# A change to a kernel

A Trainium2 kernel in Tile. Each change is traced through the code before it is run; then its result is given, and at the end why.

## The inputs

From the reference program:

~~~python
D_MODEL = 2048
BATCH = 1
SEQ = 128
DEPTH = 1
DEC_BATCH = 1
DEC_SEQ = 512
PAST_LEN = 128
GRID_W = 64
MIX_W = D_MODEL
GROUP_W = MIX_W // 4
POOL_WINDOWS = (2, 4, 8, 16)
POOL_CH = GROUP_W // len(POOL_WINDOWS)
LRU_W = GROUP_W
LRU_BLOCKS = 8
LRU_BLOCK_W = LRU_W // LRU_BLOCKS
LRU_CONV = 4
LRU_C = 8.0
CM_W = GROUP_W
CM_CONV = 31
NA_HEADS = 8
NA_HEAD_DIM = GROUP_W // NA_HEADS
NA_KH = 8
NA_KW = 16
Q_BLOCK = 128
D_FF = ((8 * D_MODEL // 3 + 255) // 256) * 256
N_MOD = 6
P_POOL = 0
P_LRU_X = P_POOL + GROUP_W
P_LRU_G = P_LRU_X + LRU_W
P_CM = P_LRU_G + LRU_W
P_QKV = P_CM + 2 * CM_W
D_IN = P_QKV + 3 * GROUP_W
EPS = 1e-6
NEG_INF = -1e30
kernel_name = 'hybrid_pool_lru_conv_natten_prefix_step'
~~~

The reference program's inputs, by name, type and shape:

~~~text
x_prompt: float32 [1, 128, 2048]
x_sample: float32 [1, 512, 2048]
cache_k: float32 [1, 1, 128, 8, 64]
cache_v: float32 [1, 1, 128, 8, 64]
state_lru: float32 [1, 1, 2, 512]
c: float32 [1, 2048]
c_ctx: float32 [2048]
w_ada: float32 [1, 2048, 12288]
b_ada: float32 [1, 12288]
g_pre_mix: float32 [1, 2048]
g_post_mix: float32 [1, 2048]
g_pre_ffn: float32 [1, 2048]
g_post_ffn: float32 [1, 2048]
w_in: float32 [1, 2048, 4096]
pool_w: float32 [1, 4, 128, 128]
pool_scale: float32 [1, 512]
lru_conv_w: float32 [1, 4, 512]
lru_conv_b: float32 [1, 512]
lru_gate_w: float32 [1, 2, 2, 8, 64, 64]
lru_gate_b: float32 [1, 2, 2, 512]
lru_lambda: float32 [1, 2, 512]
cm_dw_w: float32 [1, 31, 512]
cm_dw_b: float32 [1, 512]
cm_ln_g: float32 [1, 512]
cm_ln_b: float32 [1, 512]
cm_pw_w: float32 [1, 512, 512]
cm_pw_b: float32 [1, 512]
na_rpb: float32 [1, 8, 15, 31]
w_out: float32 [1, 2048, 2048]
ffn_w1: float32 [1, 2048, 5632]
ffn_w3: float32 [1, 2048, 5632]
ffn_w2: float32 [1, 5632, 2048]
~~~

## The kernel

This version passes the check below. Parts that the changes do not touch are left out, as marked.

~~~python
from contextlib import ExitStack
import concourse.bass as bass
import concourse.tile as tile
from concourse import mybir
from concourse._compat import with_exitstack
F32 = mybir.dt.float32
F32R = mybir.dt.float32r
AF = mybir.ActivationFunctionType
ALU = mybir.AluOpType
AX = mybir.AxisListType
P = 128
D = 2048
TP = 128
TS = 512
T = TP + TS
NT = T // P
KD = D // P
KH = 4
NFF = 44
TH = T // 2
KP = KD // 2
CHUNKS = (8, 8, 8, 8, 8, 4)
NC = len(CHUNKS)
XA = 384
# ... lines 25 to 29 left out
V_DWW, V_DWB, V_LNG, V_LNB, V_PWB, V_BADA = 88, 212, 216, 220, 224, 228
NV = 228 + 96
def f32(ap):
    return ap.bitcast(F32)
class Stream:
    def __init__(self, nc, pools, part_pools):
        self.nc, self.pools, self.part_pools = nc, pools, part_pools
# ... lines 37 to 41 left out
        self.raw, self.parts = {}, {}
    def add(self, src, dims, split, where="raw"):
# ... lines 44 to 59 left out
    def load(self):
        while self.loaded < len(self.items):
            src, dims, split, where = self.items[self.loaded]
            pool, most = self.pools[where]
            if self.out[where] >= most:
                return
            t = pool().tile([P, 1024], F32, tag="raw", name=f"raw{self.loaded}")
# ... lines 67 to 70 left out
    def cut_ahead(self, upto):
        while self.cut <= upto and self.cut < len(self.pieces):
            j, half = self.pieces[self.cut]
            if j >= self.loaded:
                return
            src, dims, split, where = self.items[j]
            if split:
# ... lines 78 to 83 left out
                t = self.raw[j][:, half * n:half * n + n]
                hi = pool.tile([P, 512], F32R, tag="hi", name=f"hi{self.cut}")
                lo = pool.tile([P, 512], F32R, tag="lo", name=f"lo{self.cut}")
                self.nc.scalar.copy(hi[:, 0:n], t)
                self.nc.vector.tensor_tensor(out=lo[:, 0:n], in0=t, in1=f32(hi[:, 0:n]), op=ALU.subtract)
                self.parts[self.cut] = (hi, lo, i)
                self.part_out[i] += 1
                if half:
                    self.raw.pop(j)
                    self.out[where] -= 1
            self.cut += 1
    def take(self, hold=0):
        i = self.at
        for j in [j for j in self.parts if j < i - hold]:
            self.part_out[self.parts.pop(j)[2]] -= 1
        for j in [j for j in self.raw if not self.items[j][2] and j < self.pieces[i][0]]:
            self.raw.pop(j)
            self.out[self.items[j][3]] -= 1
        self.load()
        self.cut_ahead(i)
        self.load()
        self.cut_ahead(i + self.ahead)
        self.load()
        self.at += 1
        j, half = self.pieces[i]
        src, dims, split, where = self.items[j]
        if split:
            hi, lo, _ = self.parts[i]
            d = (dims[0] // 2,) + tuple(dims[1:])
            return self.view(hi, d), self.view(lo, d)
        return self.view(self.raw[j], dims)
@with_exitstack
def backbone(ctx: ExitStack, tc: tile.TileContext, a, outs):
    nc = tc.nc
    y_all, o_k, o_v, o_st = outs
    pool = lambda name, bufs=1, **kw: ctx.enter_context(tc.tile_pool(name=name, bufs=bufs, **kw))
    const = pool("const")
    smallp = pool("smallp")
    wctx = ExitStack()
# ... lines 123 to 131 stand in the diff
        return ps.tile([P, 512], F32, tag="b", name=name)
    def mm(out, lhsT, rhs, start, stop):
        nc.tensor.matmul(out=out, lhsT=lhsT, rhs=rhs, start=start, stop=stop)
    vec = const.tile([P, NV], F32, name="vec")
    cst = const.tile([P, P + 96], F32, name="cst")
    ident = cst[:, 0:P]
    ones = const.tile([P, 1], F32, name="ones")
    eps = const.tile([P, 1], F32, name="eps")
    cs = const.tile([P, KD, 32], F32, name="cs")
    S1 = const.tile([P, KD, 2], F32, name="S1")
    H1 = const.tile([P, KD, 2], F32, name="H1")
    S2 = const.tile([P, KD, 2], F32, name="S2")
    H2 = const.tile([P, KD, 2], F32, name="H2")
    gm1 = const.tile([P, 512], F32, name="gm1")
    gm2 = const.tile([P, 512], F32, name="gm2")
    lc = const.tile([P, 2, 8], F32, name="lc")
# ... lines 148 to 158 stand in the diff
        return c.enter_context(tc.tile_pool(name=name, bufs=bufs, **kw)), c
    def small(name):
        return smallp.tile([P, 1], F32, tag="r", name=name, bufs=12)
    def rsqrt_steps(r, v, t):
        nc.scalar.activation(out=r, in_=v, func=AF.Sqrt)
        nc.vector.reciprocal(out=r, in_=r)
        yield
# ... lines 166 to 170 left out
    def rsqrt(r, v, t):
        for _ in rsqrt_steps(r, v, t):
            pass
    def token_sum(b, src, first, last):
        for t in range(NT):
            mm(b[:, t:t + 1], src[:, t * P:(t + 1) * P], ones, first, last)
    def spread(v, name):
        bs = [bank(name + "a"), bank(name + "b")]
        for t in range(NT):
            b, c = (bs[0], t) if t < 3 else (bs[1], t - 3)
            mm(b[:, c * P:(c + 1) * P], v[:, t:t + 1].to_broadcast([P, P]), ident, True, True)
        return bs
    ud = dram.tile([32, P, T], F32, name="ud")
    x2d = dram.tile([NT, P, D], F32, name="x2d")
    gd = dram.tile([2, 2, D], F32, name="gd")
    ggd = dram.tile([NFF // 2, P, 2, T], F32, name="ggd")
# ... lines 187 to 192 left out
    st = Stream(nc, {"raw": (lambda: rawp, 4), "ada": (lambda: pools["ada"], 5)},
                [(lambda: partp, 4), (lambda: pools["part"], Count("n"))])
    w_in, w_out, w1, w3, w2 = a["w_in"], a["w_out"], a["w1"], a["w3"], a["w2"]
    def ada_item(m0, sub, k):
        return (a["w_mod"][m0 // 3, sub, k], (2, 512), False, "ada" if m0 == 0 else "raw")
    def gate_item(m, half, k):
        return (a["w_gate"][m // 3, half, k], (4, 256), False)
# ... lines 200 to 218 left out
    def merge(main, side, upto=None):
        upto = upto or len(main)
# ... lines 221 to 227 left out
    fillers = []
    def advance(n=1):
        for _ in range(n):
# ... lines 231 to 253 left out
    def ada_end(m0, sub, dS, dH, vg, then):
# ... lines 255 to 263 left out
        for m, q0, dst in ((m0, 0, dH), (m0 + 1, 2, dS)):
            bias = vec[:, V_BADA + 16 * m + 4 * sub:V_BADA + 16 * m + 4 * sub + 4].rearrange(
                "p (j b o) -> p j b o", b=2, o=1)
            nc.vector.tensor_tensor(
                out=dst[:, ks, :].rearrange("p (j b) c -> p j b c", b=2),
                in0=pv[:, q0:q0 + 2, :, 0:2], in1=bias.to_broadcast([P, 2, 2, 2]), op=ALU.add)
        nc.vector.tensor_scalar(out=dS[:, ks, :], in0=dS[:, ks, :], scalar1=1.0, scalar2=None, op0=ALU.add)
        nc.vector.tensor_tensor(
            out=dS[:, ks, :], in0=dS[:, ks, :],
            in1=vec[:, vg + 4 * sub:vg + 4 * sub + 4].rearrange("p (k o) -> p k o", o=1).to_broadcast([P, 4, 2]),
            op=ALU.mult)
        if then is not None:
# ... lines 276 to 278 left out
    def gate_steps(m, dst, row):
        def one(k, half):
            cc = slice(half * 256, half * 256 + 256)
            def emit():
                if k == 0:
                    acc_bank[m] = bank(f"gate{m}_{half}")
                if k == KD - 4:
                    rws = [rowp.tile([P, 512], F32, tag="row", name=f"row{m}_{half}_{i}") for i in range(2)]
# ... lines 287 to 291 left out
                for q in range(4):
                    mm(b[32 * q:32 * q + 32, 0:256], cs[:, k, :], g[:, q, :], k == 0, k == KD - 1)
                if k == KD - 1:
                    b = acc_bank.pop(m)
                    rws = acc_bank.pop((m, "rows"))
                    nc.vector.tensor_tensor(out=dst[:, cc], in0=b[:, 0:256], in1=rws[0][:, cc], op=ALU.add)
                    nc.vector.tensor_tensor(out=dst[:, cc], in0=dst[:, cc], in1=rws[1][:, cc], op=ALU.mult)
                    if half:
                        for cond in range(2):
                            nc.gpsimd.dma_start(out=gd[row, cond].rearrange("(q x) -> q x", q=4),
                                                in_=dst[cond:P:32, :])
            return [gate_item(m, half, k)], emit
        return [one(k, half) for half in range(2) for k in range(KD)]
    u = {}
    parts = {}
    ready = {}
    def gemm_b(b0, b1, hi, lo, ks, first, last):
        for kk, k in enumerate(ks):
# ... lines 310 to 318 stand in the diff
        if n >= N_KEPT and n < 32:
            f = order[n][2]
            t = sb(f"u{f}")
            nc.sync.dma_start(out=t, in_=ud[f])
            parts[f] = t
    def first_step(i):
        fs = first_order[2 * i:2 * i + 2]
        def emit(e):
            hi, lo = st.take()
            f = fs[e]
            b0, b1 = bank(f"w{f}a"), bank(f"w{f}b")
            gemm_b(b0, b1, hi[:, 0], lo[:, 0], range(KC0), True, True)
            t = sb(f"u{f}")
            nc.scalar.copy(t[:, 0:XA], b0[:, 0:XA])
            nc.scalar.copy(t[:, XA:T], b1[:, 0:T - XA])
# ... lines 334 to 338 left out
        src = a["w_in"][i * 2:i * 2 + 2, :, 0:KC0, :].rearrange("f p k c -> p f k c")
        def both():
            emit(0)
            emit(1)
        return [(src, (2, KC0, P), True)], both
    def last_step(n):
        kind, i, f = order[n]
        def emit(g):
            if g == 0:
                part_load(n + 1)
                acc_bank["w"] = (bank(f"w{f}a"), bank(f"w{f}b"))
            b0, b1 = acc_bank["w"]
            k0 = KC0 + 6 * g
            hi, lo = st.take()
            gemm_b(b0, b1, hi, lo, range(k0, k0 + 3), g == 0, False)
            advance()
            hi, lo = st.take()
            gemm_b(b0, b1, hi, lo, range(k0 + 3, k0 + 6), False, g == 1)
            if g == 1:
                t = parts.pop(f)
                if kind == "q":
                    o = sb(f"q{i}")
                    nc.vector.tensor_tensor(out=o[:, 0:P], in0=b0[:, 0:P], in1=t[:, 0:P], op=ALU.add)
                    ov = o[:, P:T].rearrange("p (t r c) -> p r t c", t=4, r=8)
                    tv = t[:, P:T].rearrange("p (r t c) -> p r t c", t=4, r=8)
                    nc.vector.tensor_tensor(
                        out=ov[:, 0:4], in0=b0[:, P:XA].rearrange("p (r t c) -> p r t c", t=4, r=4),
                        in1=tv[:, 0:4], op=ALU.add)
                    nc.vector.tensor_tensor(
                        out=ov[:, 4:8], in0=b1[:, 0:T - XA].rearrange("p (r t c) -> p r t c", t=4, r=4),
                        in1=tv[:, 4:8], op=ALU.add)
                    t = o
                else:
                    nc.vector.tensor_tensor(out=t[:, 0:XA], in0=b0[:, 0:XA], in1=t[:, 0:XA], op=ALU.add)
                    nc.vector.tensor_tensor(out=t[:, XA:T], in0=b1[:, 0:T - XA], in1=t[:, XA:T], op=ALU.add)
                    if kind == "cg":
                        nc.scalar.activation(out=t, in_=t, func=AF.Sigmoid)
                u[kind, i] = t
                ready[kind, i] = True
        it = lambda g: [(a["w_in"][31 - n, :, KC0 + 6 * g:KC0 + 6 * g + 6, :], (6, P), True)]
# ... lines 379 to 393 stand in the diff
    def attention():
        raws, combs, vtoks, kvps = {}, {}, {}, {}
        def load_raw(hp):
            r_ = sb(f"rpb{hp}")[:, 0:512].rearrange("p (e x) -> p e x", e=2)
            nc.gpsimd.dma_start(out=r_, in_=a["rpb"][:, 2 * hp:2 * hp + 2, :])
            raws[hp] = r_
        def pre(hp):
            r_ = raws.pop(hp)
            comb = pools["x"].tile([P, 3, 512], F32, tag="comb", name=f"comb{hp}")
            for ty in range(3):
                nc.vector.tensor_tensor(
                    out=comb[:, ty, :].rearrange("p (x j) -> p x j", j=32),
                    in0=r_.rearrange("p e (x j) -> p (e x) j", j=32),
                    in1=mask[:, ty:ty + 1, :].to_broadcast([P, 16, 32]), op=ALU.add)
            combs[hp] = comb
            v = u["v", hp]
            vv = v[:, P:T].rearrange("p (r c) -> p r c", r=8)
            vws = []
            for t in range(4):
                c0, n = cols(t)
                if t % 2 == 0:
                    vw = sb(f"vw{hp}_{t}")
                w_ = vw[:, 256 * (t % 2):256 * (t % 2) + 8 * n]
                nc.scalar.copy(w_.rearrange("p (r c) -> p r c", r=8), vv[:, :, c0:c0 + n])
                vws.append(w_)
# ... lines 419 to 421 left out
            vtok = pools["x"].tile([P, 8, P], F32, tag="vtok", name=f"vtok{hp}", bufs=2)
            kvp = pools["x"].tile([P, 2, P], F32, tag="kvp", name=f"kvp{hp}", bufs=2)
            bs = [bank(f"vt{hp}_{i}") for i in range(3)]
            for t in range(4):
                c0, n = cols(t)
# ... lines 427 to 431 left out
            for t in range(4):
                c0, n = cols(t)
                nc.scalar.copy(vtok[0:4 * n, 2 * t:2 * t + 2, :].rearrange("p g c -> p (g c)"),
                               bs[t // 2][0:4 * n, t % 2 * 256:t % 2 * 256 + 256])
            nc.scalar.copy(kvp.rearrange("p g c -> p (g c)"), bs[2][:, 0:256])
# ... lines 437 to 441 left out
        def score(hp, t):
# ... lines 443 to 445 left out
            for e in range(2):
# ... lines 447 to 449 left out
                else:
                    c0, n = cols(t)
# ... lines 452 to 457 left out
            both = list(zip(pb, prs, s4s))
            if t == 4:
# ... lines 460 to 464 left out
                for b, pr, s4 in both:
                    nc.scalar.activation(out=pr[:, 0:P], in_=b[:, 0:P], func=AF.Exp, scale=0.125,
                                         bias=s4[:, 0:1], accum_out=s4[:, 1:2])
            else:
                c0, w = cols(t)
# ... lines 470 to 481 left out
                for b, pr, s4 in both:
                    nc.scalar.activation(out=pr[:, 0:n], in_=pr[:, 0:n], func=AF.Exp,
                                         bias=s4[:, 0:1], accum_out=s4[:, 1:2])
# ... lines 485 to 489 left out
        def turn(hp, t, prs):
            res = []
            for e in range(2):
# ... lines 493 to 498 left out
                else:
                    c0, w = cols(t)
# ... lines 501 to 558 left out
    def conv():
        for i in range(4):
# ... lines 561 to 567 left out
            side = pools["x"].tile([P, T], F32, tag="side", name=f"side{i}", bufs=2)
            nc.gpsimd.memset(side[:, P:T], 0.0)
            for to, s in ((side, slice(0, P)), (o, slice(P, T))):
                nc.scalar.activation(out=to[:, s], in_=x[:, s], func=AF.Identity, scale=w[:, 15:16],
                                     bias=vec[:, V_DWB + i:V_DWB + i + 1])
            for n, d in enumerate([d for d in range(-15, 16) if d]):
                for s0, m in SEQS:
                    lo_, hi_ = max(0, -d), min(m, m - d)
# ... lines 576 to 579 left out
                    else:
                        t = pools["x"].tile([P, TS], F32, tag="tap", name=f"tap{i}_{n}_{s0}", bufs=4)
                        nc.scalar.activation(out=t[:, 0:m - abs(d)], in_=x[:, si], func=AF.Copy,
                                             scale=w[:, 15 + d:16 + d])
# ... lines 584 to 589 left out
                cm["sum"] = sb("cmsum")
            if i:
                nc.gpsimd.tensor_tensor(out=cm["sum"], in0=cm["sum"] if i > 1 else cm[0], in1=o, op=ALU.add)
    def conformer_end():
# ... lines 594 to 626 left out
        for i in range(4):
            yield
            nc.vector.tensor_tensor(out=cm[i], in0=cm[i], in1=rs, op=ALU.mult)
            nc.scalar.activation(out=cm[i], in_=cm[i], func=AF.Silu, scale=vec[:, V_LNG + i:V_LNG + i + 1],
                                 bias=vec[:, V_LNB + i:V_LNB + i + 1])
        for _ in range(2):
# ... lines 633 to 680 left out
    def lru():
# ... lines 682 to 688 left out
        def gates(d, i):
            for g in range(2):
# ... lines 691 to 695 left out
                for h, s in enumerate(HALF):
                    nc.scalar.activation(out=o[:, s], in_=bs[h][:, 0:s.stop - s.start], func=AF.Sigmoid,
                                         bias=vec[:, V_LGB + idx:V_LGB + idx + 1])
# ... lines 699 to 708 left out
        def scan(d, i):
            a_, b_, m_ = ri.pop((i, 0)), ri.pop((i, 1)), ms_.pop(i)
# ... lines 711 to 728 left out
        for i in range(4):
# ... lines 730 to 736 left out
            for j, d in ((0, -2), (1, -1), (3, 1)):
                for s0, n in SEQS:
                    lo_, hi_ = max(0, -d), min(n, n - d)
# ... lines 740 to 750 left out
        for d in range(2):
# ... lines 752 to 759 left out
            if d == 0:
                while not ready.get(("lg", 3)):
# ... lines 762 to 776 left out
    def mixers():
        pools["x"], c = scope("mixp")
        yield from conv()
        yield from conformer_end()
        c.close()
        pools["x"], c = scope("lrup")
        yield from lru()
        c.close()
        pools["x"], c = scope("attp")
        yield from attention()
        c.close()
# ... lines 788 to 793 left out
    pools["s"], s_ctx = scope("sp", 24)
    pools["ada"], ada_ctx = scope("adap", 5)
    ct = sb("ct")
    nc.scalar.dma_start(out=ct[:, 0:32], in_=a["ct"])
    ctv = ct[:, 0:32].rearrange("p (k o c) -> p k o c", o=1, c=2)
    nc.scalar.activation(out=cs.rearrange("p k (r c) -> p k r c", c=2), in_=ctv.to_broadcast([P, KD, 16, 2]),
                         func=AF.Silu)
    xt = []
    for k in range(KD):
        t = sb(f"xT{k}")
# ... lines 804 to 817 stand in the diff
            h_low(k)
    def norms():
        for k in range(4, KD):
            nc.vector.tensor_tensor(out=xt[k], in0=xt[k], in1=rs1, op=ALU.mult)
            if k % 2:
                yield
# ... lines 824 to 827 left out
    for sub in range(2):
        rest += ada_steps(3, sub, S2, H2, V_GPF)
    later = [x for sub in (2, 3) for x in ada_steps(3, sub, S2, H2, V_GPF)]
    p_c1 = add(merge([x for n in range(32) for x in last_step(n)], rest))
    is_main = [not any(e is y for _, y in rest) for e in p_c1]
    kgroups = []
    for y0 in (Y_CM, Y_LRU, Y_ATT, Y_POOL):
        for h in range(2):
            kgroups.append((y0 + 2 * h, row_of[y0] // 2 + h))
    wbank, mix, gbank = {}, {}, {}
    def wout_step(n, gi, ts):
        y0, kg = kgroups[gi]
        def emit():
            if gi == 0:
# ... lines 842 to 863 stand in the diff
                        nc.vector.tensor_tensor(out=mix[t][:, cc], in0=b, in1=g, op=ALU.mult)
                advance()
        return [(w_out[kg, n], (2, 512), True)], emit
    p_wo = [add([wout_step(0, gi, range(NT)) for gi in range(8)])]
    p_wo.append(add(merge([wout_step(1, gi, range(NT)) for gi in range(8)], later[:16])))
# ... lines 869 to 947 stand in the diff
            mm(o, hi[0][:, j, :], cl[i][:, j, :], False, False)
        for j in range(KP):
            mm(o, lo[0][:, j, :], ch[i][:, j, :], False, j == KP - 1)
# ... lines 951 to 1010 stand in the diff
        if p < NFF // 2:
            r = pools["x"].tile([P, 2, T], F32, tag="graw", name=f"graw{p}", bufs=2)
            nc.gpsimd.dma_start(out=r, in_=ggd[p])
            gh["raw", p] = r
    def g_split(p):
        r = gh.pop(("raw", p))
        for e in range(2):
            f = 2 * p + e
            gh[f] = pools["g"].tile([P, T], F32R, tag="gh", name=f"gh{f}")
            gl[f] = pools["g"].tile([P, T], F32R, tag="gl", name=f"gl{f}")
            nc.scalar.copy(gh[f], r[:, e, :])
            nc.vector.tensor_tensor(out=gl[f], in0=r[:, e, :], in1=f32(gh[f]), op=ALU.subtract)
    def ff2_step(c, n, kg):
        cc = slice(n * 512, n * 512 + 512)
        cf = CHUNKS[c]
        last = c == NC - 1
        by_tile = last and n >= 2
        def evac(t, n):
            b = wbank.pop(t)
            cc = slice(n * 512, n * 512 + 512)
            if c == 0:
                if t not in acc:
                    acc[t] = pools["x"].tile([P, D], F32, tag="acc", name=f"acc{t}", bufs=5)
                nc.scalar.copy(acc[t][:, cc], b)
            else:
                nc.vector.tensor_tensor(out=acc[t][:, cc], in0=b, in1=acc[t][:, cc], op=ALU.add)
            if last:
                jk = pools["x"].tile([P, 512], F32, tag="jk", name=f"jf{n}_{t}")
# ... lines 1039 to 1042 left out
                else:
                    gated[t, n] = tailp.tile([P, 512], F32, tag="gt", name=f"gt{n}_{t}", bufs=4)
# ... lines 1045 to 1047 left out
        def part(t, kk, hi, lo):
            tt = slice(t * P, (t + 1) * P)
            f = F0[c] + kk
            mm(wbank[t], gh[f][:, tt], hi[:, 0, :], kk == 0, False)
            mm(wbank[t], gh[f][:, tt], lo[:, 0, :], False, False)
            mm(wbank[t], gl[f][:, tt], hi[:, 0, :], False, kk == cf - 1)
        def emit():
            for h in range(2):
                kk = 2 * kg + h
# ... lines 1057 to 1059 left out
                hi, lo = st2.take()
# ... lines 1061 to 1095 left out
    def rms_scale(t, n, name, at=0):
# ... lines 1097 to 1101 left out
    def gate_rows(row, cond, to, cols=slice(0, D)):
# ... lines 1103 to 1107 left out
    def decay():
        lam = vec[:, V_LAM:V_LAM + 8]
        z, s_, q_, p_, m_ = (sm[:, i, :] for i in range(5))
# ... lines 1111 to 1134 left out
    b = bank("ss")
    rs1 = sb("rs1")
    st.load()
    for k in range(KD):
        sq = sb(f"sq{k}")
        nc.scalar.activation(out=sq, in_=xt[k], func=AF.Square)
# ... lines 1141 to 1146 left out
    nc.vector.tensor_scalar(out=v1, in0=b[:, 0:NT], scalar1=1.0 / D, scalar2=EPS, op0=ALU.mult, op1=ALU.add)
    rsqrt(r1, v1, w1_)
    for h, b in enumerate(spread(r1, "rs1")):
        nc.scalar.copy(rs1[:, HALF[h]], b[:, 0:HALF[h].stop - HALF[h].start])
    for k in range(4):
        nc.vector.tensor_tensor(out=xt[k], in0=xt[k], in1=rs1, op=ALU.mult)
    run(p_ada0[5:])
    advance(3)
    st.cut_ahead(st.at + 1)
    drain()
    st.ahead = 12
    fillers += [norms(), decay()]
    run(p_c0)
    drain()
    ada_ctx.close()
    fillers += [mixers()]
    pool_f = pooling()
    for e, main in zip(p_c1, is_main):
        e()
        if main:
            advance()
            if ready.get(("v", 3)) and pool_f not in fillers and not ready.get("pool"):
                fillers.append(pool_f)
                ready["pool"] = True
    ready["w_in"] = True
    for i in range(4):
        put_f32(Y_LRU + i, y_lru.pop(i))
    run(p_wo[0][0:4])
    drain()
    for i in range(4):
# ... lines 1177 to 1185 stand in the diff
    run(p_wo[1])
    dgs, x_next = {}, {}
    def x_load(t, n):
        if t < NT:
            x = pools["x"].tile([P, 512], F32, tag="xt", name=f"xm{t}_{n}", bufs=4)
            nc.gpsimd.dma_start(out=x, in_=a["x"][t * P:(t + 1) * P, n * 512:(n + 1) * 512])
            x_next[t, n] = x
    def chain_a(t):
        xp = pools["x"]
        rs = rms_scale(t, 4, f"m{t}")
        for n in range(4):
            cc = slice(n * 512, n * 512 + 512)
            nc.vector.scalar_tensor_tensor(out=mix[t][:, cc], in0=mix[t][:, cc], scalar=rs, in1=x_next.pop((t, n)),
                                           op0=ALU.mult, op1=ALU.add)
            x_load(t + 1, n)
            if n == 1:
                yield
        nc.gpsimd.dma_start(out=x2d[t], in_=mix[t])
        for n in range(4):
            cc = slice(n * 512, n * 512 + 512)
            jk = xp.tile([P, 512], F32, tag="tm", name=f"jm{n}_{t}", bufs=3)
            nc.scalar.activation(out=jk, in_=mix[t][:, cc], func=AF.Square, accum_out=ssq[:, t, 4 + n:5 + n])
        yield
        r2 = rms_scale(t, 4, f"n{t}", 4)
        dg = xp.tile([P, P], F32, tag="dg", name=f"dg{t}", bufs=5)
# ... lines 1211 to 1320 stand in the diff
    pools["g"], g_ctx = scope("gp", 16, side="right")
    st2 = Stream(nc, {"raw": (lambda: raw2, 4)}, [(lambda: part2, 4), (lambda: pools["part"], Count("n"))])
    st = st2
    ff = [add([ff2_step(c, n, kg) for n in range(4) for kg in range(CHUNKS[c] // 2)]) for c in range(NC)]
    st2.ahead = 4
    st2.load()
# ... lines 1327 to 1332 left out
    for c in range(NC - 1):
        todo = list(range(F0[c + 1] // 2, (F0[c + 1] + CHUNKS[c + 1]) // 2)) if c + 1 < NC - 1 else []
        for i, e in enumerate(ff[c]):
            e()
            if todo and i % 3 == 2:
                p = todo.pop(0)
                g_split(p)
                g_load(p + 2)
        for f in range(F0[c], F0[c] + CHUNKS[c]):
            gh.pop(f), gl.pop(f)
    g_ctx.close()
    pools["g"], g_ctx = scope("gq", 4)
# ... lines 1345 to 1347 left out
    tailp, t_ctx = scope("tailp", side="right")
    G2 = tailp.tile([P, 2, D], F32, name="G2")
    for cond in range(2):
        gate_rows(1, cond, G2[:, cond, :])
    x2s = []
    for t in range(NT):
        x = tailp.tile([P, D], F32, name=f"x2_{t}")
        nc.gpsimd.dma_start(out=x, in_=x2d[t])
        x2s.append(x)
    pools["part"], part_ctx = scope("partx2", 4, side="right")
# ... lines 1358 to 1360 left out
    part_ctx.close()
    t_ctx.close()
# ... lines 1363 to 1372 left out
def _constants():
    import numpy as np
    if not _CONST:
# ... lines 1376 to 1382 left out
        for g, w in enumerate(WINDOWS):
            for s0, n in SEQS:
                pos = np.arange(n)
                lo, hi = np.clip(pos - w // 2, 0, n), np.clip(pos - w // 2 + w, 0, n)
# ... lines 1387 to 1389 left out
def _layout(x):
    import numpy as np
    A = {k: np.asarray(v) for k, v in x.items()}
# ... lines 1393 to 1437 left out
def kernel(**inputs):
# ... lines 1439 to 1448 left out
    for i, shape in enumerate(((T, D), (TP, 512), (TP, 512), (2, 512))):
        outs.append(nc.dram_tensor(f"out_{i}_dram", shape, F32, kind="ExternalOutput").ap())
# ... lines 1451 to 1456 left out
~~~

## The check

Each version is built for the chip and then run in the instruction-level simulator with its race detector on. The run must end, and the outputs must be finite and agree with the reference within bounds. A version can fail by a data race, a semaphore race, a deadlock, NaN or inf, wrong values, a read of memory that it has not written, or a refusal by the build. The simulator fills memory that was never written with NaN and refuses most reads of bytes that still belong to an earlier tile. Tile gives a tile its slot at its first write; tiles of one tag take their slots in the order in which the code first writes them, while other ready work may be reordered; a deadlock over slots is found when the kernel is built. The race detector takes semaphore waits and drains, with what follows from them, as order. Queue order serves between TensorE's matmuls and transposes, except in the row-tile case below; on another engine it does not order a compute instruction's write after an earlier compute instruction's read, whatever the distance. It also counts as data races, when nothing orders them, two engines on one PSUM bank and 32-partition quadrant, reads included; two matmuls from different row tiles of one tiling mode into one bank and quadrant; and two Pool instructions in which different Q7 cores both read or both write the same 16 partitions, the cores being counted from each operand's start partition. A wait on an engine's compute instruction covers its earlier compute instructions. Most reads of SBUF or PSUM bytes last written under another tensor's name are refused, padding included.

## Change 1, to the kernel above

~~~diff
--- before.py
+++ after.py
@@ -123,9 +123,9 @@
     rawp = wctx.enter_context(tc.tile_pool(name="rawp", bufs=4))
     partp = wctx.enter_context(tc.tile_pool(name="partp", bufs=4))
     rowp = wctx.enter_context(tc.tile_pool(name="rowp", bufs=2))
-    rhctx, rlctx = ExitStack(), ExitStack()
-    rhp = rhctx.enter_context(tc.tile_pool(name="rhp", bufs=1, side="right"))
-    rlp = rlctx.enter_context(tc.tile_pool(name="rlp", bufs=1, side="right"))
+    wsctx, ractx = ExitStack(), ExitStack()
+    wslots = wsctx.enter_context(tc.tile_pool(name="wslots", bufs=8, side="right"))
+    rap = ractx.enter_context(tc.tile_pool(name="rap", bufs=1, side="right"))
     ps = pool("ps", 8, space=bass.MemoryType.PSUM)
     dram = pool("dram", 1, space=bass.MemoryType.DRAM)
     def bank(name):
@@ -148,11 +148,19 @@
     sm = const.tile([P, 8, 8], F32, name="sm")
     ssq = const.tile([P, NT, 8], F32, name="ssq")
     mask = cst[:, P:P + 96].rearrange("p (t j) -> p t j", t=3)
-    RhG = [rhp.tile([P, 4, T], F32R, name=f"RhG{k}") for k in range(KD // 4)]
-    RlG = [rlp.tile([P, 4, T], F32R, name=f"RlG{k}") for k in range(KD // 4)]
-    Rh = [RhG[k // 4][:, k % 4, :] for k in range(KD)]
-    Rl = [RlG[k // 4][:, k % 4, :] for k in range(KD)]
     HALF = (slice(0, XA), slice(XA, T))
+    RG = [[(rap.tile([P, 4, XA], F32R, name=f"RA{w}{k}") if h == 0 else
+            wslots.tile([P, 4, T - XA], F32R, tag="w", name=f"RB{w}{k}")) for k in range(KD // 4)]
+          for w in "hl" for h in range(2)]
+    Rh = [tuple(RG[h][k // 4][:, k % 4, :] for h in range(2)) for k in range(KD)]
+    Rl = [tuple(RG[2 + h][k // 4][:, k % 4, :] for h in range(2)) for k in range(KD)]
+    tok = lambda r, t: r[0][:, t * P:(t + 1) * P] if t < 3 else r[1][:, (t - 3) * P:(t - 2) * P]
+    def split_r(k, t):
+        for h, s in enumerate(HALF):
+            nc.scalar.copy(Rh[k][h], t[:, s])
+    def low_r(k, t):
+        for h, s in enumerate(HALF):
+            nc.vector.tensor_tensor(out=Rl[k][h], in0=t[:, s], in1=f32(Rh[k][h]), op=ALU.subtract)
     pools = {}
     def scope(name, bufs=1, **kw):
         c = ExitStack()
@@ -310,9 +318,9 @@
             s0, s1 = first and kk == 0, last and kk == len(ks) - 1
             for w, r, x, y in ((hi, Rh, s0, False), (hi, Rl, False, False), (lo, Rh, False, s1)):
                 if b0 is not None:
-                    mm(b0[:, 0:XA], w[:, kk, :], r[k][:, 0:XA], x, y)
+                    mm(b0[:, 0:XA], w[:, kk, :], r[k][0], x, y)
                 if b1 is not None:
-                    mm(b1[:, 0:T - XA], w[:, kk, :], r[k][:, XA:T], x, y)
+                    mm(b1[:, 0:T - XA], w[:, kk, :], r[k][1], x, y)
     def sb(name):
         return pools["s"].tile([P, T], F32, tag="s", name=name)
     def part_load(n):
@@ -379,15 +387,15 @@
         return [(it(0), lambda: emit(0)), (it(1), lambda: emit(1))]
     def put_y(k, b0, b1, func, bias, scale):
         tmp = sb(f"y{k}")
-        for b, s in ((b0, HALF[0]), (b1, HALF[1])):
+        for h, (b, s) in enumerate(((b0, HALF[0]), (b1, HALF[1]))):
             n = s.stop - s.start
             kw = {} if bias is None else {"bias": bias}
-            nc.scalar.activation(out=Rh[k][:, s], in_=b[:, 0:n], func=func, scale=scale, **kw)
+            nc.scalar.activation(out=Rh[k][h], in_=b[:, 0:n], func=func, scale=scale, **kw)
             nc.scalar.activation(out=tmp[:, s], in_=b[:, 0:n], func=func, scale=scale, **kw)
-        nc.vector.tensor_tensor(out=Rl[k], in0=tmp, in1=f32(Rh[k]), op=ALU.subtract)
+        low_r(k, tmp)
     def put_f32(k, t):
-        nc.scalar.copy(Rh[k], t)
-        nc.vector.tensor_tensor(out=Rl[k], in0=t, in1=f32(Rh[k]), op=ALU.subtract)
+        split_r(k, t)
+        low_r(k, t)
     Y_CM, Y_POOL, Y_ATT, Y_LRU = 0, 4, 8, 12
     row_of = {Y_POOL: 0, Y_LRU: 4, Y_CM: 8, Y_ATT: 12}
     y_att, y_lru = {}, {}
@@ -804,14 +812,14 @@
         nc.sync.dma_start(out=t, in_=a["xT"][k])
         xt.append(t)
     def h_low(k):
-        nc.vector.tensor_tensor(out=Rl[k], in0=xt[k], in1=f32(Rh[k]), op=ALU.subtract)
+        low_r(k, xt[k])
         xt[k] = None
     def h_make(k):
         t = xt[k]
         for cond, s in ((0, slice(0, TP)), (1, slice(TP, T))):
             nc.vector.tensor_scalar(out=t[:, s], in0=t[:, s], scalar1=S1[:, k, cond:cond + 1],
                                     scalar2=H1[:, k, cond:cond + 1], op0=ALU.mult, op1=ALU.add)
-        nc.scalar.copy(Rh[k], t)
+        split_r(k, t)
         if k % 4:
             h_low(k - 1)
         if k % 4 == 3:
@@ -842,22 +850,22 @@
                 for t in ts:
                     wbank[t] = bank(f"wo{n}_{t}")
             if gi == 5 and 0 in ts:
-                gbank["G"] = pools["x"].tile([P, 512], F32, tag="g0", name=f"g0_{n}")
+                gbank["G"] = pools["y"].tile([P, 512], F32, tag="g0", name=f"g0_{n}")
                 gate_rows(0, 0, gbank["G"], slice(n * 512, n * 512 + 512))
             for kk in range(2):
                 hi, lo = st.take()
                 k = y0 + kk
                 s0, s1 = gi == 0 and kk == 0, gi == 7 and kk == 1
                 for t in ts:
-                    tt = slice(t * P, (t + 1) * P)
-                    mm(wbank[t], Rh[k][:, tt], hi[:, 0, :], s0, False)
-                    mm(wbank[t], Rh[k][:, tt], lo[:, 0, :], False, False)
-                    mm(wbank[t], Rl[k][:, tt], hi[:, 0, :], False, s1)
+                    mm(wbank[t], tok(Rh[k], t), hi[:, 0, :], s0, False)
+                    mm(wbank[t], tok(Rh[k], t), lo[:, 0, :], False, False)
+                    mm(wbank[t], tok(Rl[k], t), hi[:, 0, :], False, s1)
                     if s1:
                         b = wbank.pop(t)
                         cc = slice(n * 512, n * 512 + 512)
                         if t not in mix:
-                            mix[t] = pools["x"].tile([P, D], F32, tag="mix", name=f"mix{t}", bufs=5)
+                            mix[t] = pools["y" if t < 2 else "x"].tile([P, D], F32, tag="mix", name=f"mix{t}",
+                                                                       bufs=2 if t < 2 else 3)
                         jk = pools["x"].tile([P, 512], F32, tag="tm", name=f"jk{n}_{t}", bufs=3)
                         nc.scalar.activation(out=jk, in_=b, func=AF.Square, accum_out=ssq[:, t, n:n + 1])
                         g = gbank.pop("G") if t == 0 else gbank[1][:, cc]
@@ -869,79 +877,87 @@
     p_wo.append(add(merge([wout_step(n, gi, (0, 1, 2)) for n in (2, 3) for gi in range(8)], later[16:])))
     p_wo.append(add([wout_step(n, gi, (3, 4)) for n in (2, 3) for gi in range(8)]))
     NP = 7
-    TOKENS = (((0, 0), (1, 1), ALU.add), ((0, 1), (1, 1), ALU.subtract), ((0, 0), None, None),
-              ((1, 0), (0, 0), ALU.subtract), ((0, 0), (0, 1), ALU.add), ((1, 1), None, None),
-              ((1, 0), (1, 1), ALU.add))
-    WEIGHTS = (((0, 0), (1, 1), ALU.add, False), ((1, 0), (1, 1), ALU.add, False), ((0, 1), (1, 1), ALU.subtract, False),
-               ((0, 1), (0, 0), ALU.add, True), ((1, 1), None, None, True), ((1, 0), (0, 0), ALU.subtract, True),
-               ((0, 0), None, None, True))
-    BLOCKS = ((0, 0), (1, 1), (1, 0), (0, 1))
-    ch, cl, hal = [None] * NP, [None] * NP, [None, None]
+    ch, cl = [None] * NP, [None] * NP
+    A = {}
     units = [(p, wh) for p in range(NFF // 2) for wh in range(2)]
     raw, half, held, cs_, bk = {}, {}, {}, {}, {}
-    N_W, N_HI = 5, 3
-    room = {"w": 0, "hi": 0, "plain": 0, "most": 2, "extra": []}
+    room = [[lambda: wslots, 8], [lambda: pools["w"], 0]]
+    def slot(name, dt=F32):
+        for i, r in enumerate(room):
+            if r[1] > 0:
+                r[1] -= 1
+                return r[0]().tile([P, KP, P], dt, tag="w", name=name), i
+        raise AssertionError("no slot for " + name)
+    def give(got):
+        room[got[1]][1] += 1
+    def left():
+        return sum(r[1] for r in room)
+    EARLY = 2
+    steps = [(u_, i) for u_ in range(EARLY) for i in range(2)]
+    steps += [(u_, i) for u_ in range(len(units)) for i in range(2 if u_ < EARLY else 0, NP)]
+    B11, B21, B12, B22 = (0, 0), (1, 0), (0, 1), (1, 1)
+    loads, later_loads = [], []
+    for u_ in range(len(units)):
+        for kf in (B11, B21, B12, B22):
+            loads.append((u_, kf, False))
+    loads[2:2] = [(1, B11, True), (1, B21, True)]
     at = {"load": 0}
-    def slot(name, dt=F32, tag="w", own=False):
-        if dt == F32 and room["extra"] and not own:
-            return room["extra"].pop(0), "extra"
-        most = N_W if tag == "w" else N_HI
-        if room[tag] >= most or (dt == F32 and room["plain"] >= room["most"]):
-            return None
-        room[tag] += 1
-        room["plain"] += dt == F32
-        return pools["w"].tile([P, KP, P], dt, tag=tag, name=name, bufs=most), ("plain" if dt == F32 else tag)
-    def give(got):
-        if got[1] == "extra":
-            room["extra"].append(got[0])
-        elif got[1] == "plain":
-            room["plain"] -= 1
-            room["w"] -= 1
+    def load_weights(spare, until=None):
+        while at["load"] < len(loads) and left() > spare and until not in raw:
+            u_, kf, early = loads[at["load"]]
+            p, wh = units[u_]
+            got = slot(f"B{kf[0] + 1}{kf[1] + 1}_{wh}_{p}_{int(early)}")
+            nc.sync.dma_start(out=got[0], in_=(w1 if wh == 0 else w3)[p, kf[0], kf[1]])
+            raw[u_, kf, early] = got
+            at["load"] += 1
+    def block(u_, kf, early=False):
+        if (u_, kf, early) not in raw:
+            load_weights(0, (u_, kf, early))
+        return raw[u_, kf, early]
+    def minus(out, x, y):
+        nc.vector.tensor_tensor(out=out[0], in0=x[0], in1=y[0], op=ALU.subtract)
+    def weight_sum(s):
+        u_, i = steps[s]
+        early = 0 < u_ < EARLY and i < 2
+        keep = False
+        if i == 0:
+            t, keep = block(u_, B11, early), not early
+        elif i == 1:
+            t, keep = block(u_, B21, early), not early
+        elif i == 2:
+            b22 = block(u_, B22)
+            t1, t4 = block(u_, B11), block(u_, B21)
+            minus(t1, block(u_, B12), t1)
+            t2 = raw[u_, "t2", False] = slot(f"t2_{u_}")
+            minus(t2, b22, t1)
+            minus(t4, t2, t4)
+            t = raw.pop((u_, B21, False))
+        elif i == 3:
+            t = raw.pop((u_, B11, False))
+        elif i == 4:
+            t = raw.pop((u_, B12, False))
+            minus(t, raw[u_, B22, False], t)
+        elif i == 5:
+            t = raw.pop((u_, "t2", False))
         else:
-            room[got[1]] -= 1
-    def load_weights(upto=None):
-        while at["load"] < min(4 * len(units), upto or 9999):
-            if upto is None and len(room["extra"]) + min(room["most"] - room["plain"], N_W - room["w"]) < 2:
-                return
-            u_, b_ = divmod(at["load"], 4)
-            p, wh = units[u_]
-            kf = BLOCKS[b_]
-            got = slot(f"B{kf[0] + 1}{kf[1] + 1}_{wh}_{p}", own=upto is not None and kf[1] == 0)
-            assert got is not None, "no room for a block"
-            nc.sync.dma_start(out=got[0], in_=(w1 if wh == 0 else w3)[p, kf[0], kf[1]])
-            raw[u_, kf] = got
-            at["load"] += 1
-    def weight_sum(s):
-        u_, i = divmod(s, NP)
-        x, y, op, last = WEIGHTS[i]
-        for kf in (x, y):
-            if kf is not None and (u_, kf) not in raw:
-                load_weights()
-                assert (u_, kf) in raw, ("no room for a block", s, room, list(raw))
-        bx = raw[u_, x]
-        t = bx
-        if y is not None:
-            if not last:
-                t = slot(f"t{i}_{u_}")
-                assert t is not None, "no room for a sum"
-            nc.vector.tensor_tensor(out=t[0], in0=bx[0], in1=raw[u_, y][0], op=op)
-        if last:
-            raw.pop((u_, x))
-        hi = slot(f"hi{i}_{u_}", F32R, "hi")
+            t = raw.pop((u_, B22, False))
+        if early:
+            raw.pop((u_, (B11, B21)[i], True))
+        hi = slot(f"hi{i}_{u_}", F32R)
         nc.scalar.copy(hi[0], t[0])
-        half[s] = (t, hi)
+        half[s] = (t, keep, hi)
     def weight_low(s):
-        t, hi = half.pop(s)
-        u_, i = divmod(s, NP)
+        t, keep, hi = half.pop(s)
+        u_, i = steps[s]
         lo = slot(f"lo{i}_{u_}", F32R)
-        assert lo is not None, "no room for a part"
         nc.vector.tensor_tensor(out=lo[0], in0=t[0], in1=f32(hi[0]), op=ALU.subtract)
-        give(t)
+        if not keep:
+            give(t)
         held[s] = (hi, lo)
     def product(s):
-        u_, i = divmod(s, NP)
+        u_, i = steps[s]
         hi, lo = held.pop(s)
-        b = bk[u_, i] = bank(f"m{i}_{u_}")
+        b = bk[s] = bank(f"m{i}_{u_}")
         o = b[:, 0:TH]
         for j in range(KP):
             mm(o, hi[0][:, j, :], ch[i][:, j, :], j == 0, False)
@@ -951,60 +967,75 @@
         give(lo)
         give(hi)
     def gather(s):
-        u_, i = divmod(s, NP)
+        u_, i = steps[s]
         p, wh = units[u_]
+        if wh not in cs_:
+            cs_[wh] = cs_["tile"][:, wh]
         c = cs_[wh]
         c11, c12, c21, c22 = c[:, 0, 0:TH], c[:, 1, 0:TH], c[:, 0, TH:T], c[:, 1, TH:T]
-        b = bk.pop((u_, i))[:, 0:TH]
-        def plus(o):
-            nc.vector.tensor_tensor(out=o, in0=b, in1=o, op=ALU.add)
-        def minus(o):
-            nc.vector.scalar_tensor_tensor(out=o, in0=b, scalar=-1.0, in1=o, op0=ALU.mult, op1=ALU.add)
+        second = c[:, :, TH:T]
+        b = bk.pop(s)[:, 0:TH]
+        both = b.rearrange("p (o t) -> p o t", o=1).to_broadcast([P, 2, TH])
+        def plus(o, x):
+            nc.vector.tensor_tensor(out=o, in0=x, in1=o, op=ALU.add)
         if i == 0:
-            nc.scalar.copy(c22, b)
             nc.scalar.copy(c11, b)
+            nc.scalar.copy(c12, b)
         elif i == 1:
-            plus(c11)
+            plus(c11, b)
         elif i == 2:
-            nc.scalar.copy(c12, b)
-            plus(c22)
+            nc.vector.scalar_tensor_tensor(out=c21, in0=b, scalar=-1.0, in1=c12, op0=ALU.mult, op1=ALU.add)
         elif i == 3:
-            plus(c22)
+            plus(c12, b)
+            nc.scalar.copy(c22, c12)
         elif i == 4:
-            plus(c12)
-            minus(c11)
+            plus(second, both)
         elif i == 5:
-            plus(c11)
-            nc.scalar.copy(c21, b)
+            plus(c[:, 1, :].rearrange("p (o t) -> p o t", o=2), both)
+            plus(c21, b)
         else:
-            plus(c21)
-            minus(c22)
+            plus(c12, b)
             if wh == 0:
                 nc.scalar.activation(out=c, in_=c, func=AF.Silu)
             else:
                 nc.vector.tensor_tensor(out=c, in0=c, in1=cs_[0], op=ALU.mult)
                 nc.gpsimd.dma_start(out=ggd[p], in_=c)
+    def token_slot(name, dt=F32R, where=None):
+        return pools[where or "c"].tile([P, KP, TH], dt, tag="c", name=name)
+    QS = [slice(2 * q, 2 * q + 2) for q in range(4)]
+    def token_parts(i, src, before=None):
+        for q in range(5):
+            if q < 4:
+                if before is not None:
+                    before(q)
+                nc.scalar.copy(ch[i][:, QS[q], :], src(q))
+            if q:
+                nc.vector.tensor_tensor(out=cl[i][:, QS[q - 1], :], in0=src(q - 1), in1=f32(ch[i])[:, QS[q - 1], :],
+                                        op=ALU.subtract)
+            if q % 2:
+                yield
+    def token_op(out, x, y, op):
+        return lambda q: nc.vector.tensor_tensor(out=out[:, QS[q], :], in0=x[:, QS[q], :], in1=y[:, QS[q], :], op=op)
     def token_sums(i):
-        x, y, op = TOKENS[i]
-        blk = lambda q, t, k: hal[t][:, 4 * q + k:4 * q + 4:2, :]
-        srcs = []
-        for q in range(4):
-            qs = slice(2 * q, 2 * q + 2)
-            src, got = blk(q, *x), None
-            if y is not None:
-                got = slot(f"ts{i}_{q}")
-                v = got[0].rearrange("p a b -> p (a b)")[:, 0:2 * TH].rearrange("p (a b) -> p a b", a=2)
-                nc.vector.tensor_tensor(out=v, in0=src, in1=blk(q, *y), op=op)
-                src = v
-            nc.scalar.copy(ch[i][:, qs, :], src)
-            srcs.append((qs, src, got))
-            if q:
-                token_low(i, *srcs[q - 1])
-        token_low(i, *srcs[3])
-    def token_low(i, qs, src, got):
-        nc.vector.tensor_tensor(out=cl[i][:, qs, :], in0=src, in1=f32(ch[i])[:, qs, :], op=ALU.subtract)
-        if got is not None:
-            give(got)
+        a11, a12, a21, a22 = (A.get(k) for k in ((0, 0), (0, 1), (1, 0), (1, 1)))
+        if i == 6:
+            s4 = [slot(f"s4_{q}") for q in range(4)]
+            v = [g[0].rearrange("p a b -> p (a b)")[:, 0:2 * TH].rearrange("p (a b) -> p a b", a=2) for g in s4]
+            for q in range(4):
+                nc.vector.tensor_tensor(out=v[q], in0=a12[:, QS[q], :], in1=a22[:, QS[q], :], op=ALU.subtract)
+            ch[i], cl[i] = token_slot("ch6", where="c1"), token_slot("cl6", where="c2")
+            for _ in token_parts(i, lambda q: v[q]):
+                pass
+            for g in s4:
+                give(g)
+            return
+        src, before = {2: (a22, None), 3: (a22, token_op(a22, a21, a22, ALU.add)),
+                       4: (a21, token_op(a21, a11, a21, ALU.subtract)),
+                       5: (a22, token_op(a22, a22, a11, ALU.subtract))}[i]
+        w = ("c2", "c1") if i == 5 else ("c3", "c3")
+        ch[i], cl[i] = token_slot(f"ch{i}", where=w[0]), token_slot(f"cl{i}", where=w[1])
+        for _ in token_parts(i, lambda q: src[:, QS[q], :], before):
+            pass
     gh, gl, acc, late, gated = {}, {}, {}, [], {}
     F0 = [sum(CHUNKS[:c]) for c in range(NC)]
     def g_load(p):
@@ -1177,9 +1208,10 @@
         put_f32(Y_ATT + i, y_att.pop(i))
     s_ctx.close()
     pools["x"], x_ctx = scope("xp")
+    pools["y"], y_ctx = scope("yp")
     pools["part"], part_ctx = scope("partx", 3)
     more["n"] = 3
-    G = pools["x"].tile([P, D], F32, tag="G", name="G")
+    G = pools["y"].tile([P, D], F32, tag="G", name="G")
     gate_rows(0, 1, G)
     gbank[1] = G
     run(p_wo[0][4:])
@@ -1211,110 +1243,93 @@
         nc.vector.tensor_scalar(out=dg, in0=ident, scalar1=r2, scalar2=None, op0=ALU.mult)
         dgs[t] = dg
         yield
-    def chain_b(t):
+    def chain_b(t, h=None):
         cond = 0 if t == 0 else 1
-        xp = pools["x"]
-        dg = dgs.pop(t)
-        tt = slice(t * P, (t + 1) * P)
+        dg = dgs[t]
+        halves = [x for x in range(2) if t * P < (x + 1) * TH and (t + 1) * P > x * TH]
+        h = halves[0] if h is None else h
+        lo_, hi_ = max(t * P, h * TH), min((t + 1) * P, (h + 1) * TH)
+        n = hi_ - lo_
         for kq in range(4):
-            b = bank(f"tp{t}_{kq}")
+            b = bank(f"tp{t}_{h}_{kq}")
             for j in range(4):
                 k = 4 * kq + j
-                mm(b[:, j * P:(j + 1) * P], mix[t][:, k * P:(k + 1) * P], dg, True, True)
+                mm(b[:, j * P:j * P + n], mix[t][:, k * P:(k + 1) * P], dg[:, lo_ - t * P:hi_ - t * P], True, True)
             for j in range(4):
                 k = 4 * kq + j
-                for h in range(2):
-                    lo_, hi_ = max(t * P, h * TH), min((t + 1) * P, (h + 1) * TH)
-                    if lo_ < hi_:
-                        nc.scalar.activation(out=hal[h][:, k, lo_ - h * TH:hi_ - h * TH],
-                                             in_=b[:, j * P + lo_ - t * P:j * P + hi_ - t * P], func=AF.Identity,
-                                             scale=S2[:, k, cond:cond + 1], bias=H2[:, k, cond:cond + 1])
-            yield
-    def chains_a(ts):
-        for t in ts:
-            yield from chain_a(t)
-    def chains_ab():
-        for kind, t in ((0, 3), (1, 0), (1, 1), (0, 4), (1, 2), (1, 3), (1, 4)):
-            yield from (chain_b if kind else chain_a)(t)
+                o = A[h, k % 2][:, k // 2, lo_ - h * TH:hi_ - h * TH]
+                if j % 2:
+                    nc.vector.tensor_scalar(out=o, in0=b[:, j * P:j * P + n], scalar1=S2[:, k, cond:cond + 1],
+                                            scalar2=H2[:, k, cond:cond + 1], op0=ALU.mult, op1=ALU.add)
+                else:
+                    nc.scalar.activation(out=o, in_=b[:, j * P:j * P + n], func=AF.Identity,
+                                         scale=S2[:, k, cond:cond + 1], bias=H2[:, k, cond:cond + 1])
+            yield
+    def idle(n):
+        for _ in range(n):
+            yield
+    def one_by_one(*gens):
+        for g in gens:
+            yield from g
     for n in range(4):
         x_load(0, n)
     run(p_wo[2])
     drain()
-    fillers.append(chains_a((0, 1, 2)))
+    ractx.close()
+    pools["c1"], c1_ctx = scope("c1", 4, side="right")
+    A[0, 0], A[0, 1] = (token_slot(f"a1{k + 1}", F32, "c1") for k in range(2))
+    ch[0], cl[0] = token_slot("ch0", where="c1"), token_slot("cl0", where="c1")
+    fillers.append(one_by_one(chain_a(0), chain_a(1), chain_b(0), chain_a(2), chain_b(1), idle(1), chain_b(2, 0),
+                              token_parts(0, lambda q: A[0, 0][:, QS[q], :])))
     run(p_wo[3])
     drain()
-    rlctx.close()
-    rhctx.close()
-    h1p, h1_ctx = scope("h1p", side="right")
-    hal[1] = h1p.tile([P, KD, TH], F32, name="hb")
-    h0p, h0_ctx = scope("h0p", side="right")
-    hal[0] = h0p.tile([P, KD, TH], F32, name="ha")
-    fillers.append(chains_ab())
+    part_ctx.close()
+    y_ctx.close()
+    pools["c2"], c2_ctx = scope("c2", 4, side="right")
+    A[1, 0], A[1, 1] = (token_slot(f"a2{k + 1}", F32, "c2") for k in range(2))
+    ch[1], cl[1] = token_slot("ch1", where="c2"), token_slot("cl1", where="c2")
+    def first_weights():
+        load_weights(6)
+        yield from idle(6)
+        for s_ in range(2):
+            weight_sum(s_)
+            yield
+            weight_low(s_)
+            yield
+    fillers.append(one_by_one(chain_a(3), chain_a(4), chain_b(2, 1), token_parts(1, lambda q: A[0, 1][:, QS[q], :]),
+                              idle(4), chain_b(3), idle(2), chain_b(4)))
+    fillers.append(first_weights())
     for e in p_g2:
         e()
         advance()
     drain()
-    part_ctx.close()
     x_ctx.close()
     wctx.close()
-    cpool, c_ctx = scope("cpool")
-    for i in range(NP - 2):
-        ch[i] = cpool.tile([P, KP, TH], F32R, name=f"ch{i}")
-        cl[i] = cpool.tile([P, KP, TH], F32R, name=f"cl{i}")
-    pools["w"], w_ctx = scope("wp")
-    cs_[0] = pools["w"].tile([P, 2, T], F32, name="c0")
-    ex, ex_ctx = scope("ex")
-    room["extra"] = [ex.tile([P, KP, P], F32, name=f"ex{i}") for i in range(5)]
-    n = NP * len(units)
+    pools["c3"], c3_ctx = scope("c3", 7)
+    pools["w"], w_ctx = scope("wp", 3)
+    room[1][1] = 3
+    cs_["tile"] = pools["c3"].tile([P, 2, 2, T], F32, tag="c", name="cs")
+    n = len(steps)
     def up(s_):
         if s_ + 2 < n:
+            u_, i = steps[s_ + 2]
+            if ch[i] is None:
+                token_sums(i)
             weight_sum(s_ + 2)
         if s_:
             gather(s_ - 1)
         if s_ + 2 < n:
             weight_low(s_ + 2)
         product(s_)
-    load_weights(4)
-    token_sums(0)
-    weight_sum(0)
-    weight_low(0)
-    token_sums(1)
-    weight_sum(1)
-    weight_low(1)
-    for s_ in range(NP):
-        i = s_ + 2
-        if i == 5:
-            h0_ctx.close()
-            c5, c5_ctx = scope("c5", side="right")
-            ch[5] = c5.tile([P, KP, TH], F32R, name="ch5")
-            cl[5] = c5.tile([P, KP, TH], F32R, name="cl5")
-        if i == 6:
-            assert len(room["extra"]) == 5
-            room["extra"], room["most"] = [], 3
-            ex_ctx.close()
-            c6, c6_ctx = scope("c6")
-            ch[6] = c6.tile([P, KP, TH], F32R, name="ch6")
-            cl[6] = c6.tile([P, KP, TH], F32R, name="cl6")
-        if i < NP:
-            token_sums(i)
-        if i == 6:
-            room["most"] = 2
-            hv = hal[1].rearrange("p a b -> p (a b)")
-            cs_[1] = hv[:, 0:2 * T].rearrange("p (a b) -> p a b", a=2)
-            room["extra"] = [hv[:, 2 * T + x * KP * P:2 * T + (x + 1) * KP * P].rearrange("p (a b) -> p a b", a=KP)
-                             for x in range(3)]
+    for s_ in range(n):
         up(s_)
-        if i >= 6:
-            load_weights()
-    for s_ in range(NP, n):
-        up(s_)
-        load_weights()
+        load_weights(4 if s_ < NP * EARLY else 3)
     gather(n - 1)
-    c6_ctx.close()
     w_ctx.close()
-    c_ctx.close()
-    c5_ctx.close()
-    h1_ctx.close()
+    c3_ctx.close()
+    c2_ctx.close()
+    c1_ctx.close()
+    wsctx.close()
     raw2, raw2_ctx = scope("raw2", 4)
     part2, part2_ctx = scope("part2", 4)
     pools["x"], f_ctx = scope("fp")
~~~

### Trace

1. Hunks in order.
   - rhp/rlp become wslots (tag "w", 8 bufs, right) and rap (right).
   - RhG/RlG become RG: RA [P,4,384] in rap and RB [P,4,256] in wslots. tok, split_r and low_r are new.
   - gemm_b, put_y, put_f32, h_low and h_make use the half pairs.
   - wout_step: tok; g0, G and mix0/mix1 go to pool "y", mix2..4 stay in "x" with 3 bufs.
   - The seven products get new sums, slot accounting, load order, gather and token sums.
   - c1, c2, c3 and the wp now opened with 3 bufs take the place of cpool, ex, c5, c6, h0p, h1p and the former wp.

2. Half pairs. RG is filled in the order (h,0),(h,1),(l,0),(l,1), so `RG[h]` and `RG[2 + h]` index correctly. tok gives r[0] for t=0,1,2 (columns 0..383) and r[1] for t=3,4 (0..255). Is RA read after `ractx.close()`? p_wo[3] has ts (3, 4), hence r[1] only. Closed.

3. Slot size. RB is 4·256·4 = 4096 B and a weight tile is 8·128·4 = 4096 B. The 8 RB tiles fill all 8 slots, and their last reads are p_wo[3]'s matmuls. first_weights is appended after that, so the first block waits only on earlier work.

4. Algebra. Tokens: ch0=A11, ch1=A12, ch2=A22, ch3=S1=A21+A22 (into a22), ch4=S3=A11−A21 (into a21), ch5=S2=S1−A11 (into a22), ch6=A12−S2.
   Weights: i=2 makes t1=B12−B11, t2=B22−t1, t4=t2−B21. i=3 uses t1, i=4 B22−B12, i=5 t2, i=6 B22. These are Winograd's pairs.
   With m0..m6: c11=m0+m1. c12=m0+m3+m5+m6. c21=m0−m2+m4+m5. c22=m0+m3+m4+m5.
   In gather, `second` takes m4 into c21 and c22. `c[:, 1, :]` split with o=2 takes m5 into c12 and c22, and `plus(c21, b)` adds it to c21. All four equal the true blocks, and all four are written before Silu reads c.

5. Is a block overwritten before its plain use? For unit 0, hi0/lo0 and hi1/lo1 are cut from B11/B21 with keep=True before i=2 alters them. Unit 1's products 0 and 1 use separate early copies, and `(1,B11,False)` is loaded again for the sums. Closed.

6. Slot count by hand, L = left(). first_weights: 8, two loads 6, hi/lo twice gives 2. `room[1][1] = 3` gives 5.
   s=0: early B11 4, hi 3, lo 2, give 3, product 5, load 4.
   s=1: 3, 2, 3, 5, load B12 4.
   s=2, step (0,2): B22 3, t2 2, hi 1, lo 0, give 1, product 3.
   s=3: 2, 1, 2, 4.
   s=4: 3, 2, 3, 5, load 4. s=5 the same.
   s=6: token_sums(6) takes four s4 slots, L=0, gives them back, L=4; it ends at 4 with unit 1's B12 loaded.
   s=7, step (1,2): 3, 2, 1, 0, 1, 3.
   Later unit 2: (2,0) and (2,1) keep their blocks, 4 to 4; (2,2) 3, 2, 1, 0, 1, 3.
   From s=14 the spare is 3: (2,3)..(2,6) each end at 3 after a load. (3,0), (3,1) go 2, 1, 3. (3,2) with B22 already loaded goes 2, 1, 0, 1, 3, and this repeats. The AssertionError is never reached. Each give follows the tile's last use in code order, so real slots free before the next first write.

7. Token slots. c1: A11, A12, ch0, cl0. c2: A21, A22, ch1, cl1. c3: cs, ch2, cl2, ch3, cl3, ch4, cl4, exactly 7. All are 10240 B, cs included (2·2·640·4).
   i=5: ch5 takes A21's slot, last read at i=4. cl5 takes A11's. Does cl5's first write precede A11's last read? In token_parts, q=1 writes cl5[QS0], while `before(2)` and `before(3)` still read a11. So cl5 waits for a slot freed only by later-coded VectorE work. Does that work depend on cl5? before(2) and before(3) read a22 and a11 at QS2 and QS3 and write a22 there. The cl5 write reads a22 at QS0. The regions are disjoint and neither op is a first write of a tile, so they are ready work that can go ahead of the blocked write. A cycle arises only if dependencies were kept per whole tile. Nothing printed shows that; it stays as the residual risk.
   i=6: the s4 subtractions finish with A12 before ch6 takes its slot, and cl6 takes A22's after its last reads. Closed.

8. chain_b. t=2 spans 256..383 across TH=320. (2,0) has n=64 with dg[:,0:64] into A[0,·][256:320]. (2,1) has dg[:,64:128] into A[1,·][0:64]. t=0,1 give half 0 and t=3,4 half 1. `A[h, k % 2][:, k // 2]` keeps the former even/odd split. A11 and A12 are complete before token_parts(0) and (1). The last of S2/H2 comes from `later[16:]` in p_wo[2], drained before. dgs is no longer popped, and dg has 5 bufs for 5 tiles.
   ScalarE and VectorE both read one tp bank. The PSUM page of the Trainium skill counts that as a collision if simultaneous, but both accesses are to one tracked tile, whose same-bank pairs are serialised. Operands: one PSUM input, fp32 pointer scalars, SBUF output; legal.

9. Gather operands: each VectorE op that reads b has one PSUM input and one SBUF input. The broadcast of b is a zero-step read within one bank. cs_[0] is overwritten by unit 2 only after unit 1's multiply.

10. Pool lifetimes. mix0, mix1, G and g0 live in "y": chain_b(0) and chain_b(1) are drained before `y_ctx.close()`, and all wout steps are done. The part pool closes before p_g2, whose items are `False` for split, so no cut needs it; where p_g2 is added is left out. Left order x, y, part and c3, wp, and right order wslots, rap, then c1, c2, all close last-in first-out.

11. Space, B per partition. The base visible, before padding, is const 9336, small 48, wctx 36864.
   - p_wo[0..2]: the right side holds 32768+49152 = 81920, the same as 40960+40960 before. x+y hold the former x total, so the phase still sums to about 208552, as in the passing version.
   - p_g2: left 87720, right 32768+40960+40960 = 114688, total 202408.
   - Products: left 9384+71680+12288 = 93352, right 114688, total 208040, below 208552. Unseen constant tiles would add to both alike. It fits under about 208 KiB.

12. Weighing. No certain fault was found. The riskiest new access is cl5's first write into A11's slot, closed by `w = ("c2", "c1") if i == 5` leading to before(2)/before(3), which touch only QS2/QS3 and can run first. The forecast is a pass, with a slot deadlock as the next likeliest result.

Verdict before the run: it passes the check (chance of passing: 77 in 100).

### Result

The version deadlocked.

~~~text
DeadlockException: Deadlock detected!
Tile cl5_10139 (needed by I-10144, InstTensorTensor from kernel.py::1013) is waiting for a slot of tag 'c' of pool 'c1' (bufs=4); all of that tag's slots are held by a11_8913, a12_8914, ch0_8915, cl0_8916.
If the tiles on a line above must be live at the same time, raise bufs= for their tag or give some of them another tag.
  line 1466, in kernel: with tile.TileContext(nc) as tc:
~~~

## Trying a fix

Step 7 found this circular wait and left it as its residual risk: `cl5_10139`, needed by I-10144, wants a slot among the four of `c1`, where `a11_8913` still has the reads of `before(2)` and `before(3)` ahead. All four must precede the parts.

~~~diff
--- before.py
+++ after.py
@@ -1033,4 +1033,8 @@
                        4: (a21, token_op(a21, a11, a21, ALU.subtract)),
                        5: (a22, token_op(a22, a22, a11, ALU.subtract))}[i]
+        if i == 5:
+            for q in range(4):
+                before(q)
+            before = None
         w = ("c2", "c1") if i == 5 else ("c3", "c3")
         ch[i], cl[i] = token_slot(f"ch{i}", where=w[0]), token_slot(f"cl{i}", where=w[1])
~~~

All reads of `a11` now come before the first write of `cl5`, so its slot frees from earlier code even if `a22` were tracked as a whole. `ch5` takes the slot of `a21`, last used at i=4, and the four s4 subtractions already precede `ch6` and `cl6`. Values, tile counts and space stay the same. What remains is a fault that the deadlock hid, such as a later slot, the space total or a race. Chance of passing: 84 in 100.

The patched version passed the check.

The run confirms that the patched version passes, though it was not run on a chip. The patch cures the fault and keeps the change; it gives up the interleaving of `before(1)`, `before(2)` and `before(3)` with the parts at i=5. "All four must precede the parts" is too strong: the last reads of a11 had only to precede the first write of `cl5`. No other printed token sum needs the same mend.

## Why change 1 failed

The deciding rule follows from the slot rule given with the check: the old tile's last read has to be coded before the new tile's first write, unless other ready work is sure to pass the waiting write. The run does not show whether VectorE order or a dependency held the reads. Before the change, `ch5` and `cl5` had pool `c5` of their own, with a place for each. It was opened after `h0_ctx.close()`, so they waited at most for reads of `hal[0]` that are coded earlier.

On a chip. The build stops while the instructions are being ordered, so no program exists and nothing reaches a chip.

The trace in hindsight. Step 7 went wrong. It found the inversion, then reduced it to a residual risk because the later operations are "ready work that can go ahead of the blocked write". "May be reordered" is a permission, not a promise. Its claim that a cycle arises "only if dependencies were kept per whole tile" was likewise unsupported, and step 12 called the access closed on the same ground.

The printed code gave a clear contrast. For i=3 and i=4 the same interleaving takes slots from `c3`, where seven tiles meet seven slots and nothing has to be released. For i=6 all four subtractions reading A12 are written before `ch6` is touched. Only i=5 combines a reused slot with interleaved reads of its old tile. The weight-slot count in step 6 recounts correctly.

To carry over. When a new tile takes over a full tag's slot inside an interleaved loop, list the old tile's reads in code order and, unless those coded later are sure to pass the waiting write, require the last one before the new tile's first write. Do not count on the scheduler moving later reads on the same engine past that waiting write, even when their regions are disjoint.
